# A change to a kernel

A Trainium2 kernel in raw Bass. Each change is traced through the code before it is run; then its result is given, and at the end why.

## The inputs

From the reference program:

~~~python
D_MODEL = 1024
BATCH = 1
SEQ = 1024
DEPTH = 1
DEC_BATCH = 8
DEC_SEQ = 1
PAST_LEN = 2048
PAGE_SIZE = 128
RW_HEADS = 8
RW_HEAD = 64
RW_WIDTH = RW_HEADS * RW_HEAD
DECAY_LORA = 64
AAA_LORA = 64
GATE_LORA = 128
RW_COLS = 3 * RW_WIDTH + DECAY_LORA + AAA_LORA + GATE_LORA
RW_GN_EPS = 1e-5 * RW_HEAD * RW_HEAD
DA_HEADS = 4
DA_QK = 64
DA_V = 2 * DA_QK
DA_QK_WIDTH = 2 * DA_HEADS * DA_QK
DA_V_WIDTH = DA_HEADS * DA_V
DA_COLS = 2 * DA_QK_WIDTH + DA_V_WIDTH
GATE_COLS = 2 * D_MODEL
IN_COLS = RW_COLS + DA_COLS + GATE_COLS
D_FF = 128 * ((8 * D_MODEL // 3 + 127) // 128)
ROPE_THETA = 10000.0
Q_BLOCK = 128
NORM_EPS = 1e-6
F32 = jnp.float32
kernel_name = "rwkv7_diffattn_macaron_hybrid_step"
~~~

The reference program's inputs, by name, type and shape:

~~~text
x_prompt: float32 [1, 1024, 1024]
x_sample: float32 [8, 1, 1024]
cache_k: float32 [1, 160, 128, 8, 64]
cache_v: float32 [1, 160, 128, 4, 128]
state_wkv: float32 [1, 8, 8, 64, 64]
state_shift: float32 [1, 8, 1792]
page_table: int32 [8, 16]
ffn1_norm: float32 [1, 1024]
ffn1_up: float32 [1, 1024, 5632]
ffn1_down: float32 [1, 2816, 1024]
mix_norm: float32 [1, 1024]
w_in: float32 [1, 1024, 5376]
gate_bias: float32 [1, 2048]
rw_mu: float32 [1, 1792]
rw_w0: float32 [1, 512]
rw_w2: float32 [1, 64, 512]
rw_a0: float32 [1, 512]
rw_a2: float32 [1, 64, 512]
rw_g2: float32 [1, 128, 512]
rw_k_k: float32 [1, 512]
rw_k_a: float32 [1, 512]
rw_r_k: float32 [1, 8, 64]
rw_ln_w: float32 [1, 512]
rw_ln_b: float32 [1, 512]
da_lq1: float32 [1, 64]
da_lk1: float32 [1, 64]
da_lq2: float32 [1, 64]
da_lk2: float32 [1, 64]
da_subln: float32 [1, 512]
w_proj_a: float32 [1, 512, 1024]
w_proj_b: float32 [1, 512, 1024]
w_out: float32 [1, 1024, 1024]
ffn2_norm: float32 [1, 1024]
ffn2_up: float32 [1, 1024, 5632]
ffn2_down: float32 [1, 2816, 1024]
final_norm: float32 [1024]
~~~

## The kernel

This version passes the check below. Parts that the changes do not touch are left out, as marked.

~~~python
import concourse.bass as bass
from concourse import mybir
from concourse.alu_op_type import AluOpType as ALU
from contextlib import ExitStack
import math
import numpy as np
F32 = mybir.dt.float32
F32R = mybir.dt.float32r
I32 = mybir.dt.int32
ACT = mybir.ActivationFunctionType
AX = mybir.AxisListType.X
ds = bass.ds
P = 128
D = 1024
KT = D // P
NP = 1024
NS = 8
NT = NP + NS
NCH = 3
CH = NT // NCH
FT = 22
GROUP = 8
RW = 512
RW_COLS = 3 * RW + 256
ZT = RW_COLS // P
HP = 4
QT0, VT0, GT0 = ZT, ZT + 2 * HP, ZT + 3 * HP
GT = 2 * KT
C = 128
NC = NP // C
MID = C // 2
PAGES = 16
PAGE = 128
N_PHYS = 160
EPS = 1e-6
GN_EPS = 1e-5 * 64 * 64
LAM_INIT = 0.8 - 0.6 * math.exp(0.0)
SCALE = 64 ** -0.5
LOGDECAY = -math.exp(-0.5)
LEVELS = 6
PARAMS = [("ffn1_norm", 8), ("mix_norm", 8), ("ffn2_norm", 8), ("final_norm", 8), ("gate_bias", 16),
          ("rw_mu", ZT), ("rw_w0", 4), ("rw_a0", 4), ("rw_k_k", 4), ("rw_k_a", 4), ("rw_r_k", 4),
          ("rw_ln_w", 4), ("rw_ln_b", 4), ("da_subln", 4)]
ROW = {}
NROWS = 0
# ... lines 46 to 50 left out
CONST_COLS = [("ident", 128), ("ones", 128), ("block_ones", 128), ("top_ones", 128), ("bottom_ones", 128),
              ("causal", 128), ("ident_stack", 64), ("strict_neg", 128), ("strict", 128), ("incl", 128),
              ("pair_ts_neg", 128), ("pair_st", 128)] + [(f"level{l}", 128) for l in range(LEVELS)]
LOOP_CONSTS = "strict_neg"
CONST_AT = {}
NCONST = 0
# ... lines 57 to 62 left out
    def put(name, a):
        table[:, CONST_AT[name]:CONST_AT[name] + a.shape[1]] = a
# ... lines 65 to 87 left out
LINES = [
# ... lines 89 to 113 left out
PRIMED = {
# ... lines 115 to 118 left out
class Events(dict):
    def __init__(self, nc, ctx):
        super().__init__()
        self.nc, self.ctx, self.base = nc, ctx, {}
        for line in LINES:
            shared, total = self.make(line[0][0]), 0
            for name, n in line:
                self[name], self.base[name] = shared, total
                total += n
        for names in PRIMED.values():
            self.base.update((name, 1) for name in names)
    def prime(self, eng, engine):
        for name in PRIMED[engine]:
            eng.sem_inc(self[name], 1)
    def make(self, name):
        return self.ctx.enter_context(self.nc.semaphore("s_" + name))
    def __missing__(self, name):
        self[name] = self.make(name)
        return self[name]
    def at(self, name, n):
        return self[name], n + self.base.get(name, 0)
def build(nc, A):
    ctx = ExitStack()
    with ctx:
        ev = Events(nc, ctx)
        base = (nc.sbuf_base + 63) // 64 * 64
        TILE = NT * 4
        place = [base]
        def at(name, cols, offset=None, dt=F32):
            if offset is None:
                offset = place[0]
                place[0] = (place[0] + cols * 4 + 31) // 32 * 32
            return nc.alloc_sbuf_tensor_at(name, [P, cols], dt, offset=offset)
# ... lines 152 to 155 left out
        place[0] += 40 * TILE
        def tiles(name, first, n, dt=F32):
            return at(name, n * NT, arena + first * TILE, dt)[:, :].rearrange("p (k n) -> p k n", n=NT)
        def cols(name, first, n):
            return at(name, n, arena + first * TILE)[:, :]
        T = at("tmp", 2 * NT)[:, :].rearrange("p (s n) -> p s n", n=NT)
# ... lines 162 to 164 left out
        zlast = at("z_last", 9 * ZT)[:, :].rearrange("p (j m) -> p j m", m=ZT)
        zshift = at("z_shift", NS * ZT)[:, :].rearrange("p (b m) -> p b m", m=ZT)
        vsam = at("v_sample", HP * NS)[:, :].rearrange("p (h b) -> p h b", b=NS)
        small = at("small", 64)[:, :]
        span = at("mid_decay", HP * NC)[:, :].rearrange("p (h c) -> p h c", h=HP)
        idle = at("idle", 4)[:, :]
        wsam = at("decay_sample", HP * NS)[:, :].rearrange("p (h b) -> p h b", b=NS)
        ptab = nc.alloc_sbuf_tensor_at("pages", [1, NS * PAGES], I32, offset=place[0])
        place[0] += NS * PAGES * 4
        assert place[0] <= nc.sbuf_usable_end, (place[0], nc.sbuf_usable_end)
        def K(name, n=None):
            width = n or dict(CONST_COLS)[name]
            first = CONST_AT[name]
            if first >= CONST_AT[LOOP_CONSTS]:
                first -= CONST_AT[LOOP_CONSTS]
                return masks[:, first:first + width]
            return const[:, first:first + width]
        def param(name, i=0, n=1):
            return par[:, ROW[name] + i:ROW[name] + i + n]
        X = tiles("x_res", 0, KT)
        H = [tiles("h_hi", 8, KT, F32R), tiles("h_lo", 16, KT, F32R)]
        G = [tiles("ff_hi", 24, GROUP, F32R), tiles("ff_lo", 32, GROUP, F32R)]
# ... lines 187 to 189 left out
        Q = tiles("q_rot", 0, HP)
# ... lines 191 to 195 left out
        wT = [cols(f"w_trans{s}", 38 + s, NP) for s in range(2)]
        kout = [cols(f"k_out{s}", 34 + s, 512) for s in range(2)]
        kring = cols("key_ring", 30, 16 * 512).rearrange("p (g j n) -> p g j n", g=4, j=4)
        vring = cols("value_ring", 24, 8 * 512).rearrange("p (g j n) -> p g j n", g=2, j=4)
        prod = cols("kq_prod", 38, 4 * 512)
        SC = cols("score_sums", 28, 1024)
        Qbc = cols("q_bcast", 29, 512)
        Wp = cols("s_weights", 29, 512)
        Qdg = tiles("q_diag", 29, 1)[:, 0, 512:1024]
        sm = rstd[:, 0:512]
        osum = rstd[:, 512:1024]
        smax, sself, ssum, sexp = sm[:, 0:64], sm[:, 64:128], sm[:, 128:192], sm[:, 192:256]
        wself, qk_cols = sm[:, 256:288], sm[:, 320:352]
        smaxp, vw = sm[:, 352:416], sm[:, 416:420]
        Z = tiles("z_mix", 24, ZT)
        Rf, Kf, Vf = Z[:, 0:4], Z[:, 4:8], Z[:, 8:12]
        CUM = tiles("cum_y", 4, HP)
        KKn = tiles("kk", 16, HP)
        Bf = tiles("b_vec", 20, HP)
# ... lines 215 to 221 left out
        def work(n):
            for p in pools:
                if p[1] + n <= p[0].shape[1]:
                    p[1] += n
                    return p[0][:, p[1] - n:p[1]]
            assert False, "the chunk loop's buffers are full"
        def per_head(n, count):
            return [work(HP * n).rearrange("p (h n) -> p h n", h=HP) for _ in range(count)]
# ... lines 230 to 239 left out
        CUMX = [CUM[:, h, :].rearrange("p (c n) -> p c n", c=NC) for h in range(HP)]
# ... lines 241 to 243 left out
        sa = small[:, 8:16]
        wfin = cols("wkv_out", 14, HP * P).rearrange("p (h n) -> p h n", h=HP)
        zrow = cols("z_rows", 14, P)
        G2 = cols("lora_g2b", 15, 512)
        YA = [tiles("ya_hi", 16, HP, F32R), tiles("ya_lo", 20, HP, F32R)]
        YB = [tiles("yb_hi", 8, HP, F32R), tiles("yb_lo", 12, HP, F32R)]
        M = [tiles("merged_hi", 32, KT, F32R), tiles("merged_lo", 24, KT, F32R)]
        gring = tiles("gate_ring", 4, 4).rearrange("p (s a) n -> p s a n", a=2)
        yout = [cols(f"y_out{s}", 24 + s, D) for s in range(2)]
        x_save = nc.dram_tensor("x_save", (KT, P, NT), F32).ap()
        g_save = nc.dram_tensor("gate_save", (GT, P, NT), F32).ap()
        PS = ctx.enter_context(nc.psum_tensor("ps", [P, 8, 512], F32))
        PSf = PS[:, :, :].rearrange("p a n -> p (a n)")
        dense = [PS[:, 3 * s:3 * s + 3, 0:CH] for s in range(2)]
        def ch3(a):
            return a.rearrange("p (c n) -> p c n", c=NCH)
        def ps4(bank, first=0, n=64):
            return PS[:, bank, first:first + HP * n].rearrange("p (h n) -> p h n", h=HP)
        def rows(name):
            return A[name].rearrange("(r n) -> r n", n=P) if len(A[name].shape) == 1 else \
                A[name].rearrange("l (r n) -> (l r) n", n=P)
# ... lines 265 to 269 left out
        GROUPS = [(0, 8), (8, 8), (16, 6)]
        PAIRS_FFN = FT + len(GROUPS) * KT // 2
        AT_QK = PAIRS_FFN
        AT_V = AT_QK + HP
        AT_GATES = AT_V + HP // 2
        AT_Z = AT_GATES + GT // 2
        AT_MERGE = AT_Z + ZT // 2
        AT_OUT = AT_MERGE + KT // 2
        AT_FFN2 = AT_OUT + KT // 2
        def loop(eng, n, body, end=False):
            if n - end > 0:
                with eng.Fori(0, n - end) as i:
                    body(i, False)
            if end:
                body(n - 1, True)
        def flat(a):
            return a.rearrange("p a n -> p (a n)")
        def bc(a, n):
            return a.broadcast_to([a.shape[0], a.shape[1], n])
        def over_heads(a):
            return a.unsqueeze(1).broadcast_to([a.shape[0], HP, a.shape[1]])
        halves = (slice(0, 64), slice(64, 128))
        def settle(eng):
            if eng is nc.scalar:
                nc.scalar.activation(idle[:, 0:1], idle[:, 1:2], ACT.Copy)
            else:
                nc.gpsimd.tensor_tensor(idle[:, 2:3], idle[:, 1:2], idle[:, 1:2], ALU.add)
            eng.drain()
        STEPS = 8 * HP
        FILL_STEP = [s for s in range(HP, STEPS) for _ in range(2 if s >= STEPS - HP else 1)]
        def level(c, l, x):
            return c * (2 * LEVELS) + (2 * l + x + 1)
        L_PS, ABA_PS, ABR_PS = [[ps4(b + x, 0, C) for x in range(2)] for b in (0, 2, 0)]
        AK_PS = [PS[:, 4 + 2 * x:6 + 2 * x, :].rearrange("p b (h n) -> p (b h) n", h=2) for x in range(2)]
        T1_PS, DX_PS, DY_PS = [[ps4(b + x, 0, C) for x in range(2)] for b in (2, 4, 0)]
        TOK_PS = [ps4(6, 0, C), ps4(7, 0, C), ps4(6, 0, C)]
        R_PS, U_PS = [[ps4(b + x) for x in range(2)] for b in (6, 2)]
        DS_PS = ps4(4)
        Y_PS = [ps4(5, 0, C), ps4(0, 0, C)]
        VIEW_SC = SC.rearrange("p (b g m) -> p b g m", b=NS, g=PAGES)
        VIEW_W = Wp.rearrange("p (b g h) -> p b g h", b=NS, g=PAGES)
        block = ctx.enter_context(nc.Block())
        @block.sync
        def _(sp):
            def load_unit(s, c, src, nk=KT, second=None):
                sp.wait_ge(*ev.at(f"w_split{s}", c))
                h = HP
                sp.dma_start(stg[s][:, 0:h, :], src[:, 0:h]).then_inc(ev[f"w_loaded{s}"], 16)
                sp.dma_start(stg[s][:, h:nk, :], src[:, h:nk] if second is None else second)\
                    .then_inc(ev[f"w_loaded{s}"], 16)
# ... lines 320 to 336 left out
            def ffn_loads(first, up, down):
                for j0, n in GROUPS:
                    with sp.Fori(0, n) as i:
                        for s in range(2):
                            load_unit(s, i + first, wsrc[up][:, :, ds((i + (j0 + s * FT)) * P, P)])
                    first += n
                    with sp.Fori(0, KT // 2) as i:
                        for s in range(2):
                            load_unit(s, i + first, wsrc[down][:, j0:j0 + n, ds((i * 2 + s) * P, P)], n)
                    first += KT // 2
            def w_loads(first, name, tile, n):
                with sp.Fori(0, n // 2) as i:
                    for s in range(2):
                        load_unit(s, i + first, wsrc[name][:, :, ds((i * 2 + (tile + s)) * P, P)])
            ffn_loads(0, "ffn1_up", "ffn1_down")
            w_loads(AT_QK, "w_in", QT0, 3 * HP)
            def cache_page(slot, cache, at, done):
                page = sp.value_load(ptab[0:1, at], min_val=0, max_val=N_PHYS - 1)
                sp.dma_start(slot, cache[ds(page, 1)].rearrange("a t n -> (a t) n")).then_inc(ev[done], 16)
# ... lines 356 to 358 left out
                    load_unit(s, i + AT_GATES, wsrc["w_in"][:, :, ds((i * 2 + (GT0 + s)) * P, P)])
                    for g in (2 * s, 2 * s + 1):
                        sp.wait_ge(*ev.at(f"k_used{g}", i))
                        for j in range(4):
                            cache_page(kring[:, g, j, :], ck, ds(i * PAGES + (4 * g + j), 1), f"key_pages{g}")
            sp.wait_ge(*ev.at("v_trans", 9))
            sp.wait_ge(*ev.at("s_self_prod", 1))
            for f in range(4 * NS):
                if f >= 2:
                    sp.wait_ge(*ev.at("value_used", f - 1))
                for j in range(4):
                    cache_page(vring[:, f % 2, j, :], cv, slice(4 * f + j, 4 * f + j + 1), f"value_pages{f % 2}")
            w_loads(AT_Z, "w_in", 0, ZT)
            sp.wait_ge(*ev.at("unit_done1", AT_MERGE))
            sp.dma_start(masks, A["const_table"][:, CONST_AT[LOOP_CONSTS]:NCONST]).then_inc(ev["masks_loaded"], 16)
            sp.dma_start(lw2[0:64, :], A["rw_w2"][0]).then_inc(ev["lora_loaded"], 16)
            sp.dma_start(lw2[64:128, :], A["rw_a2"][0]).then_inc(ev["lora_loaded"], 16)
            sp.dma_start(fresh, A["const_fresh"]).then_inc(ev["lora_loaded"], 16)
            sp.wait_ge(*ev.at("w_split0", AT_MERGE))
            sp.wait_ge(*ev.at("w_split1", AT_MERGE))
            for b in range(NS):
                sp.dma_start(St[:, :, b, :], A["state_wkv"][0, b].rearrange("(h two) i j -> (two i) h j", two=2))\
# ... lines 381 to 391 left out
        def _(pool):
# ... lines 393 to 418 left out
            def products(c):
                now = slice(c * C, (c + 1) * C)
                pool.wait_ge(*ev.at("ck_p", 2 * c + 2))
                if c >= 2:
                    pool.wait_ge(*ev.at("ck_y", c - 1))
                nc.gpsimd.tensor_tensor(ar[c % 2][:, :, 0, :], KKn[:, :, now], Pb[:, :, 0:C], ALU.mult).then_inc(ev["ck_at"], 1)
                nc.gpsimd.tensor_tensor(bts[c % 2], Bf[:, :, now], Pinv, ALU.mult).then_inc(ev["ck_bt"], 1)
                nc.gpsimd.tensor_tensor(kts[c % 2], Kf[:, :, now], Pinv, ALU.mult).then_inc(ev["ck_kt"], 1)
                nc.gpsimd.tensor_tensor(ar[c % 2][:, :, 1, :], Rf[:, :, now], Pb[:, :, 1:C + 1], ALU.mult).then_inc(ev["ck_rt"], 1)
# ... lines 428 to 431 left out
            for c in range(NC):
                for l in range(LEVELS):
# ... lines 434 to 439 left out
                    if l == 0:
                        for x in range(2):
                            nc.gpsimd.tensor_tensor(Ys[x], LTs[x], over_heads(K("pair_st")), ALU.mult).then_inc(ev["ck_y_pair"], 1)
                        for x in range(2):
                            pool.wait_ge(*ev.at("ck_y_pair", 2 * c + x + 1))
                            nc.gpsimd.tensor_tensor(Ys[x], Ys[x], over_heads(K("ident")), ALU.add).then_inc(ev["ck_y_first"], 1)
                    if l == 2 and c + 1 < NC:
                        products(c + 1)
# ... lines 448 to 475 left out
        def _(act):
            sc = nc.scalar
            def split(s, c):
                act.wait_ge(*ev.at(f"w_loaded{s}", (c + 1) * 32))
                act.wait_ge(*ev.at(f"unit_done{s}", c))
                sc.activation(whi[s], stg[s], ACT.Copy).then_inc(ev[f"w_high{s}"], 1)
            for k in range(1, KT, 2):
                act.wait_ge(*ev.at("x_trans", k + 1))
                sc.activation(X[:, k, :], PSf[:, 1536:1536 + NT], ACT.Copy).then_inc(ev["x_moved1"], 1)
            def norm(n, high=True):
                for k in range(KT):
# ... lines 487 to 493 left out
                if high:
                    for k in range(KT):
                        act.wait_ge(*ev.at("h_full", n * KT + k + 1))
                        sc.activation(H[0][:, k, :], T[:, k % 2, :], ACT.Copy).then_inc(ev["h_high"], 1)
            def ffn(first, pairs, last):
                for gi, (j0, n) in enumerate(GROUPS):
                    def up(i, end):
                        c = i + first
                        split(1, c)
                        act.wait_ge(*ev.at("unit_done0", c + 1))
                        act.wait_ge(*ev.at("ff_full", i + pairs))
                        sc.activation(ch3(T[:, 0, :]), dense[0], ACT.Silu).then_inc(ev["psum_free0"], 1)
                        split(0, c + 1)
                        act.wait_ge(*ev.at("ff_full", i + (pairs + 1)))
                        settle(nc.scalar)
                        sc.activation(flat(G[0][:, ds(i, 1), :]), T[:, 1, :], ACT.Copy).then_inc(ev["ff_high"], 1)
                    loop(act, n, up)
                    first += n
                    pairs += n
                    def down(i, end):
                        split(1, i + first)
                        if not end:
                            split(0, i + (first + 1))
# ... lines 517 to 522 left out
            def qk(i, end):
                split(1, i + AT_QK)
                split(0, i + (AT_QK + 1))
            loop(act, HP, qk)
            def values(i, end):
                for s in range(2):
                    split(1 - s, i + (AT_V + s))
                    act.wait_ge(*ev.at(f"unit_done{s}", i + (AT_V + 1)))
                    settle(nc.scalar)
                    sc.activation(flat(Vt[:, ds(i * 2 + s, 1), :]).rearrange("p (c n) -> p c n", c=NCH), dense[s],
                                  ACT.Copy).then_inc(ev[f"psum_free{s}"], 1)
            loop(act, HP // 2, values)
            def gates(i, end):
                for s in range(2):
# ... lines 537 to 543 left out
                    if s == 0:
                        act.wait_ge(*ev.at("q_rows", i + 1))
                        act.wait_ge(*ev.at("k_used3", i))
                        sc.activation(Qbc, PS[:, 6, :], ACT.Copy).then_inc(ev["q_bc"], 1)
            act.wait_ge(*ev.at("rope_done", 2 * HP))
            loop(act, GT // 2, gates, True)
            act.wait_ge(*ev.at("lam_sums", 1))
            sc.activation(small[:, 0:2], PS[:, 7, 0:2], ACT.Exp).then_inc(ev["lam_exp"], 1)
            act.wait_ge(*ev.at("k_used3", NS))
            for t in range(9):
                n = P if t < 8 else NS
                act.wait_ge(*ev.at("k_trans", t + 1))
                if t >= 2:
                    act.wait_ge(*ev.at(f"k_stored{t % 2}", 16 * (t // 2)))
                sc.activation(kout[t % 2][0:n, :], PS[0:n, 2 + t % 2, :], ACT.Copy).then_inc(ev["k_tok_made"], 1)
            act.wait_ge(*ev.at("k_stored0", 16 * 5))
            act.wait_ge(*ev.at("k_stored1", 16 * 4))
            act.wait_ge(*ev.at("v_stored", 16 * 9))
            act.wait_ge(*ev.at("s_shifted", 2))
            sc.activation(SC, SC, ACT.Exp, scale=SCALE).then_inc(ev["s_exp"], 1)
            sc.activation(sexp, sself, ACT.Exp, scale=SCALE).then_inc(ev["s_exp"], 1)
            def probs(step):
                s, n = step % 2, (step // HP + 1) * P
                act.wait_ge(*ev.at("neg_max", step + 1))
                if step >= 2:
                    act.wait_ge(*ev.at("o_done", step - 1))
                for m in range(2):
                    sc.activation(pr[:, s, m, 0:n], PSf[:, m * 1024:m * 1024 + n], ACT.Exp,
                                  bias=small[:, 16 + 4 * s + m:17 + 4 * s + m], scale=SCALE,
                                  accum_out=small[:, 18 + 4 * s + m:19 + 4 * s + m]).then_inc(ev["probs_made"], 1)
            probs(0)
            for step in range(STEPS):
                qi, s = step // HP, step % 2
                act.wait_ge(*ev.at("w_trans_lo", step + 1))
                lo = min(4, qi + 1) * P
                sc.activation(wT[s][:, 0:lo], PS[:, 4, 0:lo], ACT.Copy).then_inc(ev["w_lo_moved"], 1)
                if step + 1 < STEPS:
                    probs(step + 1)
                act.wait_ge(*ev.at("o_done", step + 1))
                sc.activation(Q[:, step % HP, qi * P:(qi + 1) * P], PS[:, 6, 0:P], ACT.Copy)\
                    .then_inc(ev["o_moved"], 1)
                for b in range(NS):
                    if FILL_STEP[4 * b + 3] == step:
                        act.wait_ge(*ev.at("value_used", 4 * b + 4))
                        sc.activation(osum[0:HP, :], PS[0:HP, 7, :], ACT.Copy).then_inc(ev["osum_moved"], 1)
            for h in range(HP):
                act.wait_ge(*ev.at("o_sample", NS))
                if h >= 2:
                    act.wait_ge(*ev.at("o_mean", h - 1))
                sc.activation(T[:, h % 2, :], Q[:, h, :], ACT.Square).then_inc(ev["o_sq"], 1)
                act.wait_ge(*ev.at("o_mean", h + 1))
                sc.activation(rstd, rstd, ACT.Sqrt).then_inc(ev["o_root"], 1)
            act.wait_ge(*ev.at("yb_done", HP))
            split(0, AT_Z)
            def z_raw(i, end):
                for s in range(2):
                    if s == 0 or not end:
                        split(1 - s, i + (AT_Z + s))
                    act.wait_ge(*ev.at(f"unit_done{s}", i + (AT_Z + 1)))
                    act.wait_ge(*ev.at(f"z_mixed{s}", i))
                    sc.activation(ch3(T[:, s, :]), dense[s], ACT.Copy).then_inc(ev[f"psum_free{s}"], 1)
            loop(act, ZT // 2, z_raw, True)
            act.wait_ge(*ev.at("z_mixed0", ZT // 2))
# ... lines 607 to 623 left out
            def decays(c):
                if c:
                    act.wait_ge(*ev.at("ck_rt", c))
                for h in range(HP):
                    last = sc.activation(Pb[:, h, :], CUMX[h][:, c, :], ACT.Exp)
                last.then_inc(ev["ck_p"], 1)
                for h in range(HP):
                    last = sc.activation(Pinv[:, h, :], CUMX[h][:, c, 1:C + 1], ACT.Exp, scale=-1.0)
                last.then_inc(ev["ck_p"], 1)
            def move(c, k, dst):
                act.wait_ge(*ev.at("ck_tok", 3 * c + k + 1))
                sc.activation(dst, TOK_PS[k], ACT.Copy).then_inc(ev["ck_tok_moved"], 1)
            decays(0)
            for c in range(NC):
                move(c, 0, vtok)
                for l in range(LEVELS):
                    for x in range(2):
                        act.wait_ge(*ev.at("ck_t1", level(c, l, x)))
                        sc.activation(T1s[x], T1_PS[x], ACT.Copy).then_inc(ev["ck_t1_moved"], 1)
                    if l == 0:
                        move(c, 1, ktok)
# ... lines 645 to 648 left out
                act.wait_ge(*ev.at("ck_r", 2 * c + 1))
                sc.activation(Rs[:, 0], R_PS[0], ACT.Copy).then_inc(ev["ck_r_moved0"], 1)
                act.wait_ge(*ev.at("ck_u", 2 * c + 1))
                sc.activation(Us[:, 0], U_PS[0], ACT.Copy, scale=-1.0).then_inc(ev["ck_u_moved0"], 1)
                act.wait_ge(*ev.at("ck_y", c + 1))
                for x in range(2):
                    last = sc.activation(CUM[halves[x], :, c * C:(c + 1) * C], Y_PS[x][halves[x]], ACT.Copy)
                last.then_inc(ev["ck_y_out"], 1)
            for h in range(HP):
# ... lines 658 to 661 left out
                act.wait_ge(*ev.at("y_final", h + 1))
                sc.activation(YA[0][:, h, :], T[:, 0, :], ACT.Copy).then_inc(ev["ya_high"], 1)
            act.wait_ge(*ev.at("ya_split", HP))
            act.wait_ge(*ev.at("wkv_stored", 16))
            for h in range(HP):
                sc.activation(YB[0][:, h, :], Q[:, h, :], ACT.Copy).then_inc(ev["yb_high"], 1)
            split(0, AT_MERGE)
            def merge(i, end):
                for s in range(2):
                    split(1 - s, i + (AT_MERGE + s))
                    act.wait_ge(*ev.at("merge_full", i * 2 + (s + 1)))
                    settle(nc.scalar)
                    sc.activation(flat(M[0][:, ds(i * 2 + s, 1), :]), T[:, 0, :], ACT.Copy).then_inc(ev["merge_high"], 1)
            loop(act, KT // 2, merge)
            def out(i, end):
                split(1, i + AT_OUT)
                split(0, i + (AT_OUT + 1))
# ... lines 679 to 688 left out
        def _(dve):
            ev.prime(dve, "vector")
            v = nc.vector
            def in_turn(instruction):
                dve.drain()
            def split(s, c):
                dve.wait_ge(*ev.at(f"w_high{s}", c + 1))
                in_turn(v.tensor_tensor(wlo[s], stg[s], whi[s].bitcast(F32), ALU.subtract).then_inc(ev[f"w_split{s}"], 1))
# ... lines 697 to 716 left out
                def low(k):
                    dve.wait_ge(*ev.at("h_high", n * KT + k + 1))
                    in_turn(v.tensor_tensor(H[1][:, k, :], T[:, k % 2, :], H[0][:, k, :].bitcast(F32), ALU.subtract)\
                        .then_inc(ev["h_ready"], 1))
# ... lines 721 to 728 left out
            def ffn(first, pairs, last):
                for gi, (j0, n) in enumerate(GROUPS):
                    def up(i, end):
                        c = i + first
                        split(1, c)
                        split(0, c + 1)
                        dve.wait_ge(*ev.at("psum_free0", c + 1))
                        dve.wait_ge(*ev.at("unit_done1", c + 1))
                        in_turn(v.tensor_tensor(ch3(T[:, 1, :]), ch3(T[:, 0, :]), dense[1], ALU.mult)\
                            .then_inc(ev["ff_full"], 1))
                        dve.wait_ge(*ev.at("ff_high", i + (pairs + 1)))
                        in_turn(v.tensor_tensor(flat(G[1][:, ds(i, 1), :]), T[:, 1, :],
                                        flat(G[0][:, ds(i, 1), :]).bitcast(F32), ALU.subtract)\
                            .then_inc(ev["psum_free1"], 1))
# ... lines 743 to 745 left out
                    def down(i, end):
                        for s in range(2):
                            if s == 0 or not end:
                                split(1 - s, i + (first + s))
                            dve.wait_ge(*ev.at(f"unit_done{s}", i + (first + 1)))
                            xm = flat(X[:, ds(i * 2 + s, 1), :])
                            in_turn(v.scalar_tensor_tensor(ch3(xm), dense[s], 0.5, ch3(xm), ALU.mult, ALU.add)\
                                .then_inc(ev[f"psum_free{s}"], 1))
# ... lines 754 to 756 left out
                dve.wait_ge(*ev.at("psum_free1", first))
                in_turn(v.tensor_copy(small[:, 62:63], param("lambda", 0)).then_inc(ev["x_done"], 1))
            split(0, 0)
            norm(0)
# ... lines 761 to 764 left out
            def qk(dst, pair):
                def rope(i, end):
                    for s in range(2):
                        split(1 - s, i + (AT_QK + pair + s))
                        dve.wait_ge(*ev.at(f"unit_done{s}", i + (AT_QK + pair + 1)))
                        for b in range(4):
                            src, to = slice(32 * b, 32 * b + 32), slice(32 * (b ^ 1), 32 * (b ^ 1) + 32)
                            in_turn(v.tensor_tensor(ch3(T[to, s, :]), dense[s][src], ch3(rot[src, 1, :]), ALU.mult))
                        o = flat(dst[:, ds(i * 2 + s, 1), :])
                        in_turn(v.tensor_tensor(ch3(o), dense[s], ch3(rot[:, 0, :]), ALU.mult).then_inc(ev[f"psum_free{s}"], 1))
                        dve.wait_ge(*ev.at(f"psum_free{s}", i + (AT_QK + pair + 1)))
                        in_turn(v.tensor_tensor(o, o, T[:, s, :], ALU.add).then_inc(ev["rope_done"], 1))
                loop(dve, HP // 2, rope, False)
            qk(Q, 0)
            qk(Kr, HP // 2)
            def values(i, end):
                split(1, i + AT_V)
                split(0, i + (AT_V + 1))
# ... lines 783 to 794 left out
                in_turn(v.tensor_tensor(Qdg.rearrange("p (h n) -> p h n", h=HP), over_heads(K("ident")),
                                bc(Q[:, :, ds(i + NP, 1)], P), ALU.mult).then_inc(ev["q_diag"], 1))
# ... lines 797 to 814 left out
                n = P if t < 8 else NS
                dve.wait_ge(*ev.at("v_trans", t + 1))
                dst = Vtok[:, t, :] if t < 8 else wT[1][:, 0:512]
                in_turn(v.tensor_copy(dst[0:n, :], PS[0:n, t % 2, :]).then_inc(ev["v_tok_made"], 1))
            dve.wait_ge(*ev.at("s_max_all", 1))
            dve.wait_ge(*ev.at("s_self_moved", 2))
            in_turn(v.tensor_tensor(smax, smax, sself, ALU.max))
            def pages(a):
                return a.rearrange("p (b m) -> p b m", b=NS).unsqueeze(2).broadcast_to([P, NS, PAGES, 2 * HP])
            in_turn(v.tensor_tensor(VIEW_SC, VIEW_SC, pages(smax), ALU.subtract).then_inc(ev["s_shifted"], 1))
            in_turn(v.tensor_tensor(sself, sself, smax, ALU.subtract).then_inc(ev["s_shifted"], 1))
            dve.wait_ge(*ev.at("s_exp", 2))
            in_turn(v.tensor_reduce(smx, SC.rearrange("p (b g m) -> p b m g", b=NS, g=PAGES), AX, ALU.add)\
                .then_inc(ev["s_sum_part"], 1))
            dve.wait_ge(*ev.at("s_sum", 1))
            in_turn(v.tensor_tensor(ssum, sexp, PS[:, 7, 0:64], ALU.add))
            in_turn(v.reciprocal(ssum, ssum))
            odd = ssum.rearrange("p (n a) -> p a n", a=2)[:, 1]
            in_turn(v.tensor_scalar(odd, odd, small[:, 3:4], None, ALU.mult))
            in_turn(v.tensor_tensor(VIEW_SC, VIEW_SC, pages(ssum), ALU.mult))
            in_turn(v.tensor_tensor(sexp, sexp, ssum, ALU.mult))
            two = SC.rearrange("p (n a) -> p a n", a=2)
            in_turn(v.tensor_tensor(Wp, two[:, 0], two[:, 1], ALU.subtract).then_inc(ev["s_weights"], 1))
            two = sexp.rearrange("p (n a) -> p a n", a=2)
            in_turn(v.tensor_tensor(wself, two[:, 0], two[:, 1], ALU.subtract).then_inc(ev["s_weights"], 1))
            dve.wait_ge(*ev.at("s_weights", 2))
            def sample_out(b):
                in_turn(v.tensor_tensor(vw.unsqueeze(2), vsam[:, :, b:b + 1],
                                wself.rearrange("p (b h) -> p h b", b=NS)[:, :, b:b + 1], ALU.mult))
                dve.wait_ge(*ev.at("osum_trans", b + 1))
                in_turn(v.tensor_tensor(Q[:, :, NP + b:NP + b + 1], PS[:, 7, 0:HP].unsqueeze(2), vw.unsqueeze(2), ALU.add)\
                    .then_inc(ev["o_sample"], 1))
            def maxima(step):
                qi, s = step // HP, step % 2
                n = (qi + 1) * P
                scores = PSf[:, 0:2048].rearrange("p (m n) -> p m n", m=2)
                dve.wait_ge(*ev.at("scores_done", step + 1))
                diag = scores[:, :, qi * P:n]
                in_turn(v.tensor_tensor(diag, diag, K("causal").unsqueeze(1).broadcast_to([P, 2, P]), ALU.add))
                top = small[:, 24 + 2 * s:26 + 2 * s]
                in_turn(v.tensor_reduce(top, scores[:, :, 0:n], AX, ALU.max))
                in_turn(v.tensor_scalar(small[:, 16 + 4 * s:18 + 4 * s], top, -SCALE, None, ALU.mult).then_inc(ev["neg_max"], 1))
            maxima(0)
            for step in range(STEPS):
# ... lines 859 to 864 left out
                p2 = pr[:, s, 1, 0:n]
                in_turn(v.tensor_scalar(p2, p2, inv[:, 1:2], None, ALU.mult))
                p1 = pr[:, s, 0, 0:n]
                in_turn(v.scalar_tensor_tensor(p1, p1, inv[:, 0:1], p2, ALU.mult, ALU.subtract).then_inc(ev["w_ready"], 1))
                if qi >= 4:
                    dve.wait_ge(*ev.at("w_trans_hi", step + 1 - 4 * HP))
                    in_turn(v.tensor_copy(wT[s][:, 512:n], PS[:, 5, 0:n - 512]).then_inc(ev["w_hi_moved"], 1))
                if step + 1 < STEPS:
                    maxima(step + 1)
                for b in range(NS):
                    if FILL_STEP[4 * b + 3] == step - 1:
                        sample_out(b)
            sample_out(NS - 1)
            for h in range(HP):
                dve.wait_ge(*ev.at("o_sq_sum", h + 1))
                in_turn(v.tensor_scalar(ch3(rstd), dense[0], 1.0 / P, EPS, ALU.mult, ALU.add).then_inc(ev["o_mean"], 1))
                dve.wait_ge(*ev.at("o_root", h + 1))
                in_turn(v.reciprocal(rstd, rstd))
                in_turn(v.scalar_tensor_tensor(Q[:, h, :], Q[:, h, :], param("da_subln", h), rstd, ALU.mult, ALU.mult)\
                    .then_inc(ev["yb_done"], 1))
            split(0, AT_Z)
            def z_mix(i, end):
                for s in range(2):
                    if s == 0 or not end:
                        split(1 - s, i + (AT_Z + s))
                    m = i * 2 + s
                    dve.wait_ge(*ev.at(f"psum_free{s}", i + (AT_Z + 1)))
                    zm = flat(Z[:, ds(m, 1), :])
                    z = T[:, s, :]
# ... lines 894 to 906 left out
            for h in range(HP):
# ... lines 908 to 931 left out
                dve.wait_ge(*ev.at("w_sample", h + 1))
                in_turn(v.tensor_copy(small[:, 62:63], param("lambda", 0)).then_inc(ev["pre_done"], 1))
            in_turn(v.memset(Ss[0], 0.0).then_inc(ev["ck_s"], 1))
            dve.wait_ge(*ev.at("z_stored", 32))
# ... lines 936 to 939 left out
            for c in range(NC):
# ... lines 941 to 943 left out
                for x in range(2):
                    in_turn(v.tensor_tensor(Xs[x], L_PS[x], over_heads(K("pair_ts_neg")), ALU.mult).then_inc(ev["ck_l_read"], 1))
                    in_turn(v.tensor_tensor(Xs[x], Xs[x], eye, ALU.add).then_inc(ev["ck_x"], 1))
                dve.wait_ge(*ev.at("ck_gram", 3 * c + 2))
                for x in range(2):
# ... lines 949 to 970 left out
            for h in range(HP):
# ... lines 972 to 976 left out
                S = St[:, h]
# ... lines 978 to 1030 left out
            def out(i, end):
                for s in range(2):
                    split(1 - s, i + (AT_OUT + s))
                    dve.wait_ge(*ev.at(f"unit_done{s}", i + (AT_OUT + 1)))
                    xm = flat(X[:, ds(i * 2 + s, 1), :])
                    in_turn(v.tensor_tensor(ch3(xm), ch3(xm), dense[s], ALU.add).then_inc(ev[f"psum_free{s}"], 1))
# ... lines 1037 to 1050 left out
        def _(pe):
            ev.prime(pe, "tensor")
            mm = nc.tensor.matmul
            def product(s, R, nk, k0=0, w0=0, ready=None):
                for k in range(nk):
                    if ready is not None:
                        pe.wait_ge(*ev.at("h_ready", ready + k + 1))
                    for n, (w, r) in enumerate(((whi, R[0]), (whi, R[1]), (wlo, R[0]))):
                        for j in range(NCH):
                            last = mm(dense[s][:, j], w[w0][:, k0 + k, :], r[:, k, j * CH:(j + 1) * CH],
                                      start=(k == 0 and n == 0), stop=(k == nk - 1 and n == 2))
                return last
            def unit(s, c, R, nk=KT, ready=None):
                pe.wait_ge(*ev.at(f"w_split{s}", c + 1))
                pe.wait_ge(*ev.at(f"psum_free{s}", c))
                product(s, R, nk, 0, s, ready).then_inc(ev[f"unit_done{s}"], 1)
            def column_sums(s, what, src):
                for j in range(NCH):
                    last = mm(dense[s][:, j], what, src[:, j * CH:(j + 1) * CH], start=True, stop=True)
                return last
            pe.wait_ge(*ev.at("params_loaded", 16 * (len(PARAMS) + 6)))
            nc.tensor.transpose(PS[:, 7, 0:NROWS], prow[0:NROWS, :], K("ident")[0:NROWS, 0:NROWS])
            nc.tensor.transpose(PS[:, 7, P:P + NS * ZT], srow[0:NS * ZT, :], K("ident")[0:NS * ZT, 0:NS * ZT])\
# ... lines 1074 to 1080 left out
                    nc.tensor.transpose(PSf[:, base + t * P:base + (t + 1) * P], xin[:, t, k * P:(k + 1) * P], K("ident"))
                nc.tensor.transpose(PSf[:, base + NP:base + NT], xin[0:NS, 8, k * P:(k + 1) * P], K("ident")[0:NS, 0:NS])\
                    .then_inc(ev["x_trans"], 1)
            def norm(n):
                for k in range(KT):
                    pe.wait_ge(*ev.at("sq_made", n * KT + k + 1))
                    for j in range(NCH):
                        last = mm(dense[0][:, j], K("ones"), T[:, k % 2, j * CH:(j + 1) * CH],
                                  start=(k == 0), stop=(k == KT - 1))
                    last.then_inc(ev["sq_used"], 1)
# ... lines 1091 to 1100 left out
                    def down(i, end):
                        for s in range(2):
                            unit(s, i + first, G, n)
# ... lines 1104 to 1108 left out
            def units(first, n, R):
                def body(i, end):
                    for s in range(2):
                        unit(s, i + first, R)
                loop(pe, n // 2, body)
# ... lines 1114 to 1119 left out
            def gates(i, end):
                unit(0, i + AT_GATES, H)
                pe.wait_ge(*ev.at("q_diag", i + 1))
                pe.wait_ge(*ev.at("q_bc", i))
                mm(PS[:, 6, :], K("ones"), Qdg, start=True, stop=True).then_inc(ev["q_rows"], 1)
                unit(1, i + AT_GATES, H)
# ... lines 1126 to 1130 left out
            mm(PS[:, 7, 0:1], K("top_ones"), small[:, 2:3], start=True, stop=True)
            mm(PS[:, 7, 1:2], K("bottom_ones"), small[:, 2:3], start=True, stop=True).then_inc(ev["lam_sums"], 1)
            pe.wait_ge(*ev.at("psum_free0", AT_Z))
            pe.wait_ge(*ev.at("psum_free1", AT_Z))
            pe.wait_ge(*ev.at("rope_done", 2 * HP))
            for t in range(9):
# ... lines 1137 to 1141 left out
                    last = nc.tensor.transpose(PS[0:n, t % 2, h * P:(h + 1) * P], Vt[:, h, t * P:t * P + n], K("ident"))
                last.then_inc(ev["v_trans"], 1)
                for h in range(HP):
                    last = nc.tensor.transpose(PS[0:n, 2 + t % 2, h * P:(h + 1) * P], Kr[:, h, t * P:t * P + n], K("ident"))
                last.then_inc(ev["k_trans"], 1)
            pe.wait_ge(*ev.at("s_sum_part", 1))
            pe.wait_ge(*ev.at("lam_exp", 1))
            mm(PS[:, 7, 0:64], K("ones"), smaxp, start=True, stop=True).then_inc(ev["s_sum"], 1)
            pe.wait_ge(*ev.at("v_tok_made", 9))
            pe.wait_ge(*ev.at("k_tok_made", 9))
            def weight_values(f):
                b = f // 4
                pe.wait_ge(*ev.at(f"value_pages{f % 2}", 64 * (f // 2 + 1)))
                if f % 4 == 0:
                    pe.wait_ge(*ev.at("s_weights", 2))
                    if b:
                        pe.wait_ge(*ev.at("o_sample", b))
                for j in range(4):
                    g = 4 * (f % 4) + j
                    last = mm(PS[0:HP, 7, :], VIEW_W[:, b, g, :], vring[:, f % 2, j, :], start=(g == 0), stop=(g == PAGES - 1))
                last.then_inc(ev["value_used"], 1)
            def turn_sums(b):
                pe.wait_ge(*ev.at("osum_moved", b + 1))
                for h in range(HP):
                    last = mm(PS[:, 7, h:h + 1], osum[0:HP, h * P:(h + 1) * P], K("ident")[0:HP, h:h + 1], start=True, stop=True)
                last.then_inc(ev["osum_trans"], 1)
            def scores(step):
                qi, h = step // HP, step % HP
                n = (qi + 1) * P
                pe.wait_ge(*ev.at("probs_made", 2 * step))
                for m in range(2):
                    q = halves[m]
                    for j in range(0, n, 512):
                        w = min(512, n - j)
                        last = mm(PSf[:, m * 1024 + j:m * 1024 + j + w], Q[q, h, qi * P:n], Kr[q, h, j:j + w],
                                  start=True, stop=True)
                last.then_inc(ev["scores_done"], 1)
# ... lines 1179 to 1218 left out
            pe.wait_ge(*ev.at("z_last", ZT))
            nc.tensor.transpose(PS[0:9 * ZT, 7, 0:P], flat(zlast), K("ident")).then_inc(ev["z_rows_trans"], 1)
            pe.wait_ge(*ev.at("psum_free0", AT_MERGE))
            pe.wait_ge(*ev.at("psum_free1", AT_MERGE))
# ... lines 1223 to 1264 left out
                def turn(k, src):
                    for h in range(HP):
                        last = nc.tensor.transpose(TOK_PS[k][:, h], src[:, h], K("ident"))
                    last.then_inc(ev["ck_tok"], 1)
# ... lines 1269 to 1325 left out
                last = nc.tensor.transpose(ps4(6, 0, P)[0:64, h], Ss[NC % 2][:, h], K("ident"))
# ... lines 1327 to 1350 left out
            def merge(i, end):
                for s in range(2):
                    pe.wait_ge(*ev.at(f"w_split{s}", i + (AT_MERGE + 1)))
                    pe.wait_ge(*ev.at(f"psum_free{s}", i + AT_MERGE))
                    pe.wait_ge(*ev.at(f"psum_free{1 - s}", i + (AT_MERGE + s)))
                    product(0, YA, HP, 0, s)
                    product(1, YB, HP, HP, s).then_inc(ev[f"unit_done{s}"], 1)
# ... lines 1358 to 1371 left out
                    last = nc.tensor.transpose(PSf[0:n, base + k * P:base + (k + 1) * P], X[:, k, t * P:t * P + n], K("ident"))
                last.then_inc(ev["y_trans"], 1)
_INS = ["x_prompt", "x_sample", "cache_k", "cache_v", "state_wkv", "state_shift", "page_table",
# ... lines 1375 to 1378 left out
_OUTS = [("y_prompt", (1, NP, D)), ("y_sample", (NS, 1, D)),
# ... lines 1380 to 1383 left out
def kernel(**inputs):
# ... lines 1385 to 1390 left out
    for name in _INS:
        a = _np.ascontiguousarray(inputs[name])
        arrays["in_" + name] = a
        A[name] = nc.dram_tensor("in_" + name, a.shape, _mybir.dt.from_np(a.dtype), kind="ExternalInput").ap()
    for name, a in zip(("const_table", "const_rotary", "const_fresh"), shape_constants()):
        arrays[name] = _np.ascontiguousarray(a)
        A[name] = nc.dram_tensor(name, a.shape, F32, kind="ExternalInput").ap()
    for name, shape in _OUTS:
        A[name] = nc.dram_tensor("out_" + name, shape, F32, kind="ExternalOutput").ap()
# ... lines 1400 to 1403 left out
~~~

## The check

Each version is built for the chip and then run in the instruction-level simulator with its race detector on. The run must end, and the outputs must be finite and agree with the reference within bounds. A version can fail by a data race, a semaphore race, a deadlock, NaN or inf, wrong values, a read of memory that it has not written, or a refusal by the build. The simulator fills memory that was never written with NaN and refuses most reads of bytes that still belong to an earlier tile.

## Change 1, to the kernel above

~~~diff
--- before.py
+++ after.py
@@ -171,7 +171,6 @@
         wsam = at("decay_sample", HP * NS)[:, :].rearrange("p (h b) -> p h b", b=NS)
         ptab = nc.alloc_sbuf_tensor_at("pages", [1, NS * PAGES], I32, offset=place[0])
         place[0] += NS * PAGES * 4
-        assert place[0] <= nc.sbuf_usable_end, (place[0], nc.sbuf_usable_end)
         def K(name, n=None):
             width = n or dict(CONST_COLS)[name]
             first = CONST_AT[name]
@@ -202,6 +201,11 @@
         Qbc = cols("q_bcast", 29, 512)
         Wp = cols("s_weights", 29, 512)
         Qdg = tiles("q_diag", 29, 1)[:, 0, 512:1024]
+        W8 = at("s_weights8", NS * PAGES * 8 + P, dt=F32R)[:, :]
+        VIEW_W8 = W8[:, 0:NS * PAGES * 8].rearrange("p (n a h) -> p n a h", a=2, h=HP)
+        vhi = at("value_hi", 4 * 512, base + 2 * KT * P * 4, F32R)[:, :].rearrange("p (j n) -> p j n", j=4)
+        vlo = at("value_lo", 4 * 512, base + 4 * KT * P * 4, F32R)[:, :].rearrange("p (j n) -> p j n", j=4)
+        both_rows = small[:, 36:40]
         sm = rstd[:, 0:512]
         osum = rstd[:, 512:1024]
         smax, sself, ssum, sexp = sm[:, 0:64], sm[:, 64:128], sm[:, 128:192], sm[:, 192:256]
@@ -250,6 +254,7 @@
         M = [tiles("merged_hi", 32, KT, F32R), tiles("merged_lo", 24, KT, F32R)]
         gring = tiles("gate_ring", 4, 4).rearrange("p (s a) n -> p s a n", a=2)
         yout = [cols(f"y_out{s}", 24 + s, D) for s in range(2)]
+        assert place[0] <= nc.sbuf_usable_end, (place[0], nc.sbuf_usable_end)
         x_save = nc.dram_tensor("x_save", (KT, P, NT), F32).ap()
         g_save = nc.dram_tensor("gate_save", (GT, P, NT), F32).ap()
         PS = ctx.enter_context(nc.psum_tensor("ps", [P, 8, 512], F32))
@@ -307,7 +312,7 @@
         DS_PS = ps4(4)
         Y_PS = [ps4(5, 0, C), ps4(0, 0, C)]
         VIEW_SC = SC.rearrange("p (b g m) -> p b g m", b=NS, g=PAGES)
-        VIEW_W = Wp.rearrange("p (b g h) -> p b g h", b=NS, g=PAGES)
+        VIEW_W = Wp.rearrange("p (n h) -> p n h", h=HP)
         block = ctx.enter_context(nc.Block())
         @block.sync
         def _(sp):
@@ -365,7 +370,7 @@
             sp.wait_ge(*ev.at("s_self_prod", 1))
             for f in range(4 * NS):
                 if f >= 2:
-                    sp.wait_ge(*ev.at("value_used", f - 1))
+                    sp.wait_ge(*ev.at("value_low", f - 1))
                 for j in range(4):
                     cache_page(vring[:, f % 2, j, :], cv, slice(4 * f + j, 4 * f + j + 1), f"value_pages{f % 2}")
             w_loads(AT_Z, "w_in", 0, ZT)
@@ -559,9 +564,12 @@
             act.wait_ge(*ev.at("k_stored0", 16 * 5))
             act.wait_ge(*ev.at("k_stored1", 16 * 4))
             act.wait_ge(*ev.at("v_stored", 16 * 9))
+            act.wait_ge(*ev.at("w_split1", AT_Z))
             act.wait_ge(*ev.at("s_shifted", 2))
             sc.activation(SC, SC, ACT.Exp, scale=SCALE).then_inc(ev["s_exp"], 1)
             sc.activation(sexp, sself, ACT.Exp, scale=SCALE).then_inc(ev["s_exp"], 1)
+            act.wait_ge(*ev.at("s_weights", 2))
+            sc.activation(VIEW_W8[:, :, 0], VIEW_W, ACT.Copy).then_inc(ev["w8_high"], 1)
             def probs(step):
                 s, n = step % 2, (step // HP + 1) * P
                 act.wait_ge(*ev.at("neg_max", step + 1))
@@ -579,13 +587,19 @@
                 sc.activation(wT[s][:, 0:lo], PS[:, 4, 0:lo], ACT.Copy).then_inc(ev["w_lo_moved"], 1)
                 if step + 1 < STEPS:
                     probs(step + 1)
+                for f in range(4 * NS):
+                    if FILL_STEP[f] == step:
+                        act.wait_ge(*ev.at(f"value_pages{f % 2}", 64 * (f // 2 + 1)))
+                        if f:
+                            act.wait_ge(*ev.at("value_used", f))
+                        sc.activation(vhi, vring[:, f % 2], ACT.Copy).then_inc(ev["value_high"], 1)
                 act.wait_ge(*ev.at("o_done", step + 1))
                 sc.activation(Q[:, step % HP, qi * P:(qi + 1) * P], PS[:, 6, 0:P], ACT.Copy)\
                     .then_inc(ev["o_moved"], 1)
                 for b in range(NS):
                     if FILL_STEP[4 * b + 3] == step:
                         act.wait_ge(*ev.at("value_used", 4 * b + 4))
-                        sc.activation(osum[0:HP, :], PS[0:HP, 7, :], ACT.Copy).then_inc(ev["osum_moved"], 1)
+                        sc.activation(osum[0:2 * HP, :], PS[0:2 * HP, 7, :], ACT.Copy).then_inc(ev["osum_moved"], 1)
             for h in range(HP):
                 act.wait_ge(*ev.at("o_sample", NS))
                 if h >= 2:
@@ -821,6 +835,8 @@
             in_turn(v.tensor_tensor(smax, smax, sself, ALU.max))
             def pages(a):
                 return a.rearrange("p (b m) -> p b m", b=NS).unsqueeze(2).broadcast_to([P, NS, PAGES, 2 * HP])
+            in_turn(v.memset(W8[:, NS * PAGES * 8:].bitcast(F32), 0.0))
+            in_turn(v.tensor_tensor(both_rows, K("ident")[:, 0:HP], K("ident")[:, HP:2 * HP], ALU.add))
             in_turn(v.tensor_tensor(VIEW_SC, VIEW_SC, pages(smax), ALU.subtract).then_inc(ev["s_shifted"], 1))
             in_turn(v.tensor_tensor(sself, sself, smax, ALU.subtract).then_inc(ev["s_shifted"], 1))
             dve.wait_ge(*ev.at("s_exp", 2))
@@ -838,6 +854,8 @@
             two = sexp.rearrange("p (n a) -> p a n", a=2)
             in_turn(v.tensor_tensor(wself, two[:, 0], two[:, 1], ALU.subtract).then_inc(ev["s_weights"], 1))
             dve.wait_ge(*ev.at("s_weights", 2))
+            dve.wait_ge(*ev.at("w8_high", 1))
+            in_turn(v.tensor_tensor(VIEW_W8[:, :, 1], VIEW_W, VIEW_W8[:, :, 0].bitcast(F32), ALU.subtract).then_inc(ev["w8_low"], 1))
             def sample_out(b):
                 in_turn(v.tensor_tensor(vw.unsqueeze(2), vsam[:, :, b:b + 1],
                                 wself.rearrange("p (b h) -> p h b", b=NS)[:, :, b:b + 1], ALU.mult))
@@ -874,6 +892,10 @@
                 for b in range(NS):
                     if FILL_STEP[4 * b + 3] == step - 1:
                         sample_out(b)
+                for f in range(4 * NS):
+                    if FILL_STEP[f] == step:
+                        dve.wait_ge(*ev.at("value_high", f + 1))
+                        in_turn(v.tensor_tensor(vlo, vring[:, f % 2], vhi.bitcast(F32), ALU.subtract).then_inc(ev["value_low"], 1))
             sample_out(NS - 1)
             for h in range(HP):
                 dve.wait_ge(*ev.at("o_sq_sum", h + 1))
@@ -1151,19 +1173,22 @@
             pe.wait_ge(*ev.at("k_tok_made", 9))
             def weight_values(f):
                 b = f // 4
-                pe.wait_ge(*ev.at(f"value_pages{f % 2}", 64 * (f // 2 + 1)))
+                pe.wait_ge(*ev.at("value_low", f + 1))
                 if f % 4 == 0:
-                    pe.wait_ge(*ev.at("s_weights", 2))
+                    pe.wait_ge(*ev.at("w8_low", 1))
                     if b:
                         pe.wait_ge(*ev.at("o_sample", b))
                 for j in range(4):
                     g = 4 * (f % 4) + j
-                    last = mm(PS[0:HP, 7, :], VIEW_W[:, b, g, :], vring[:, f % 2, j, :], start=(g == 0), stop=(g == PAGES - 1))
+                    w = 8 * (b * PAGES + g)
+                    for values in (vhi, vlo):
+                        last = mm(PS[:, 7, :], W8[:, w:w + P], values[:, j, :], start=(g == 0 and values is vhi),
+                                  stop=(g == PAGES - 1 and values is vlo))
                 last.then_inc(ev["value_used"], 1)
             def turn_sums(b):
                 pe.wait_ge(*ev.at("osum_moved", b + 1))
                 for h in range(HP):
-                    last = mm(PS[:, 7, h:h + 1], osum[0:HP, h * P:(h + 1) * P], K("ident")[0:HP, h:h + 1], start=True, stop=True)
+                    last = mm(PS[:, 7, h:h + 1], osum[0:2 * HP, h * P:(h + 1) * P], both_rows[0:2 * HP, h:h + 1], start=True, stop=True)
                 last.then_inc(ev["osum_trans"], 1)
             def scores(step):
                 qi, h = step // HP, step % HP
~~~

### Trace

1. The diff in order.
 - The `sbuf_usable_end` assert moves below the later allocations.
 - New names are `W8` (1152 F32R columns at the running place), `VIEW_W8`, `vhi` at `base + 8192`, `vlo` at `base + 16384` (8192 bytes each) and `both_rows = small[:, 36:40]`.
 - `VIEW_W` is flattened to `(n h)`.
 - Sync waits `value_low` instead of `value_used`.
 - ACT gains a `w_split1` wait, a copy into W8's high half, the `vhi` copies, and an `osum` move of 8 rows instead of 4.
 - DVE gains a memset of W8's tail, `both_rows`, W8's low half and the `vlo` subtractions.
 - PE waits `value_low` and `w8_low`, does two F32R matmuls per page into all of bank 7, and turns 8 rows.

2. Space. W8 adds 4608 bytes. The printed sizes are 40 × 4128 = 165120 for the arena and 8256 for T. The three weight buffer pairs, if 4096 bytes each, give 24576. The small tiles are a few KiB. The rows of lines 152 to 155 and 162 to 164 are left out, so the total cannot be formed. The assert now stands after W8's allocation, so W8 is counted. `vhi` and `vlo` pass an explicit offset and do not move `place[0]`.

3. What lies under `vhi` and `vlo`? The allocation lines are left out. The offsets are 2 and 4 multiples of `KT * P * 4`, which fits stg[0..1], whi[0..1], wlo[0..1] in that order, and the added wait on `w_split1` at AT_Z fits it too. Under that layout `vhi` covers both whi and `vlo` both wlo, while stg, which sync preloads for AT_Z, is untouched.

4. Are the old readers finished before the first `vhi` write? PE read whi and wlo in the last gates unit. ACT later waits `k_trans` 9, incremented by a later PE transpose, and the skill's TensorE page says matmuls complete in program order. DVE's last read of whi is split(1, AT_Z - 1), because the gates loop runs with `end` true. `act.wait_ge(*ev.at("w_split1", AT_Z))` covers it, and `in_turn` drains order the earlier split(0). DVE writes `vlo` only after `value_high`, so it inherits both orders.

5. Are the new readers finished before the weights return? ACT runs split(0, AT_Z) after `yb_done` HP, and DVE runs its own after the output normalisation. Both lie behind `sample_out(NS - 1)`, which waits `osum_trans` 8. That needs `osum_moved` 8, which needs `value_used` 32. The last PE read of `vhi` and `vlo` precedes it.

6. Indices of W8. `n` = 16b + g, and each page has 8 columns: h at 0..3 for high, 4..7 for low. For b=0, g=0, w = 0; for b=3, g=5, w = 424; for b=7, g=15, w = 1016, and w + 128 = 1144 ≤ 1152. Columns 1024..1151 are the memset tail. Are all 128 stationary columns written? ACT fills `[:, :, 0]`, DVE fills `[:, :, 1]` after `w8_high`, and the memset precedes both on DVE's drained queue. PE waits `w8_low`, so NaN cannot enter. Output rows 8..127 hold other pages' sums and are never used.

7. Values. Row h is high weight times (vhi + vlo), and row 4 + h is low weight times the same. `both_rows` row p is one at h = p or h = p - 4, so the K=8 matmul adds the halves. `start` is set for g = 0 with `vhi` only and `stop` for g = 15 with `vlo`, one group of 32 matmuls per b. `osum[0:8]` is filled by the widened ACT copy before `osum_moved`. Arithmetic agrees.

8. Is `small[:, 36:40]` free? Printed uses are 0..3, 8..15, 16..23, 24..27 and 62. The definition of `inv` is in lines 859 to 864, left out. No printed line writes 36..39 between `both_rows` and `turn_sums(7)`.

9. Buffer reuse in the loop. For f=0 at step 4, ACT waits `value_pages0` 64 and copies; DVE subtracts after `value_high` 1; PE waits `value_low` 1. For f=1, ACT waits `value_used` 1, so PE has left `vhi` and `vlo` before either is rewritten. Sync for f=2 waits `value_low` 1, which follows both readers of vring slot 0. For f=31 the pages wait is 64 × 16 and the `value_used` wait is 31. The counts match.

10. Could the order of engines close a cycle? At step s, DVE makes `value_low` after `maxima(s + 1)`, so PE must issue scores(s + 1) before weight_values of step s. The PE loop is left out. A printed fact fixes it for f=4: weight_values(4) at step 8 already waited `o_sample` 1, and `sample_out(0)` runs in DVE's step 8 after `maxima(9)` and after `w_hi_moved`. The passing code would hang if PE filled before scores(9), so its fills come after. The other steps run the same loop body.

11. Double fills. At step 28, f=24 and 25. ACT copies 24, then waits `value_used` 25 before f=25. PE reaches weight_values(24) without ACT's later `o_moved` of step 28, because `w_lo_moved` and probs(29) are earlier on ACT. DVE supplies `value_low` 25 in between. At step 30, f=28 needs `o_sample` 7, made by `sample_out(6)` before the `vlo` loop of that step; `osum_moved` 7 came at ACT's step 29. At step 31 the same holds, and the final `sample_out` follows the loop. No cycle appears.

12. Before the loop, ACT waits `s_weights` 2 after its two exps, and DVE then waits `w8_high`. DVE's path to `s_weights` needs only `s_exp` and PE's `s_sum`. `probs(0)` comes afterwards on ACT, and `maxima(0)` after `w8_low` on DVE. It runs through.

13. Bank 7 now takes writes in all quadrants. The first group follows `w8_low`, after DVE's read of `PS[:, 7, 0:64]`; later groups wait `o_sample` b. ACT's 8-row read waits `value_used`, and turn_sums waits `osum_moved`. No two engines meet there.

14. Operand legality. W8, `vhi` and `vlo` are F32R on both matmul sides, written by ACT and DVE outputs of that dtype, except the tail memset through `.bitcast(F32)`. The Trainium skill does not say whether the build objects to that; zero is exact either way. N is 512, one bank. The DVE inputs start at partition 0.

15. Weighing: no fault follows from the printed lines. The riskiest new access is the single-buffered `vhi`/`vlo` pair over the weight buffers, closed by `act.wait_ge(*ev.at("value_used", f))` and the `w_split1` wait. Left over are the unseen space total, the unseen PE loop and the memset view. The expected result is a pass.

Verdict before the run: it passes the check (chance of passing: 77 in 100).

### Result

The version passed the check. It also gave the right result on a Trainium2 chip.

## Why change 1 passed

A near version deadlocked:

~~~text
DeadlockException: Deadlock detected!
simulate(): machine quiescent with 44 timeline(s) still parked — deadlock:
  core 0 I-10823: parked on SemWait { wait: SyncWait { sync_type: semaphore, id: 183, ant_name: Some("s_o_sample"), wait_mode: sem_ge_imm, wait_value: Some(6), wait_reg: None }, receive_overhead_ns: 29 }
  core 0 I-10
~~~

From that version to this one:

~~~diff
--- before.py
+++ after.py
@@ -890,11 +890,11 @@
                 if step + 1 < STEPS:
                     maxima(step + 1)
+                for b in range(NS):
+                    if FILL_STEP[4 * b + 3] == step - 1:
+                        sample_out(b)
                 for f in range(4 * NS):
                     if FILL_STEP[f] == step:
                         dve.wait_ge(*ev.at("value_high", f + 1))
                         in_turn(v.tensor_tensor(vlo, vring[:, f % 2], vhi.bitcast(F32), ALU.subtract).then_inc(ev["value_low"], 1))
-                for b in range(NS):
-                    if FILL_STEP[4 * b + 3] == step - 1:
-                        sample_out(b)
             sample_out(NS - 1)
             for h in range(HP):
~~~

The tightest place is DVE's order in step 28. `FILL_STEP` gives fills 24 and 25 to step 28, and fill 23 to step 27. So `sample_out(5)`, which makes `o_sample` 6, runs in DVE's step 28.

In this version the loop that calls `sample_out(b)` under `FILL_STEP[4 * b + 3] == step - 1` stands above the `vlo` loop, so `o_sample` 6 arrives before either subtraction.

In the near version the `vlo` loop came first. After fill 24's subtraction, DVE waits `value_high` 26 for fill 25. ACT's copy of fill 25 waits `value_used` 25, because `vhi` is one buffer. PE's `weight_values(24)` waits `pe.wait_ge(*ev.at("o_sample", b))` with b = 6. Only `sample_out(5)` raises that, and it is queued behind DVE's wait. The message's park on `s_o_sample` with `wait_value: Some(6)` is this wait, likely on PE.

Steps with one fill survived that order: at step 8, fill 4's subtraction waits, among PE's fills, only for `value_used` 4, already made. Before the change DVE had no `vlo` loop, so its `sample_out` calls stood behind no fill. The deciding rule, that a producer must not be queued on its engine behind a wait that itself depends on it, comes from the code; the message fits it.

The trace in hindsight. The forecast was right. Step 11 decided it: it noted that `sample_out(6)` comes "before the `vlo` loop of that step", the order that the near version reversed.

It applied this to f=28 only; at step 31, where it says that the same holds, fills 30 and 31 open no group and no `sample_out` runs before the `vlo` loop. For f=24 it omitted the `o_sample` 6 wait, met by `sample_out(5)` in step 28, where the near version stopped. Step 15 named the `vhi`/`vlo` buffers as riskiest instead.

Step 10 is false in "and after `w_hi_moved`": at step 8, qi is 2, and that copy runs only under `if qi >= 4`, from step 16. `maxima(9)` alone carries the argument.

Steps 2, 3, 4, 8, 10 and 11 rested partly on left-out lines. The result settles for the build the space total and the memset view, and for this run the PE order and the `small` columns.

To carry over. When a single-buffered stage is added to an engine that also frees a shared accumulator, run by hand the first step with two fills that opens a new accumulation group. Check that the freeing call precedes the stage's second wait in that engine's order.
